# A change to a kernel

A Trainium2 kernel in Tile. Each change is traced through the code before it is run; then its result is given, and at the end why.

## The inputs

From the reference program:

~~~python
D_MODEL = 1024
BATCH = 1
SEQ = 512
DEPTH = 2
GRID_W = 64
CTX_LEN = 256
SSD_HEADS = 16
SSD_HEAD_DIM = 64
SSD_INNER = SSD_HEADS * SSD_HEAD_DIM
SSD_GROUPS = 2
SSD_STATE = 128
SSD_CONV = 5
SSD_CHUNK = 128
SSD_XBC = SSD_INNER + 2 * SSD_GROUPS * SSD_STATE
HG_HEADS = 8
HG_DK = 128
HG_DV = D_MODEL // HG_HEADS
HG_INNER_K = HG_HEADS * HG_DK
HG_INNER_V = HG_HEADS * HG_DV
HG_CHUNK = 64
IN_SIZES = (SSD_INNER, SSD_XBC, 2 * SSD_HEADS, HG_INNER_K, 2 * HG_INNER_K, HG_INNER_V, HG_INNER_V)
IN_TOTAL = sum(IN_SIZES)
MIX_OUT = SSD_INNER + HG_INNER_V
CONF_KERNEL = 31
D_FF = 2816
FFN_CONV = 3
N_EVEN = (DEPTH + 1) // 2
N_ODD = DEPTH // 2
ALPHA = (2 * DEPTH) ** 0.25
BETA = (8 * DEPTH) ** -0.25
EPS = 1e-5
F32 = jnp.float32
_first_inputs = first_inputs
_narrow_inputs = first_inputs
DEPTH_2 = 1
HEAD_DIM = 64
NSA_HEADS = 6
NSA_KV_HEADS = 2
NSA_GROUP = NSA_HEADS // NSA_KV_HEADS
RWKV_HEADS = 4
MOBA_HEADS = 6
D_NSA = NSA_HEADS * HEAD_DIM
CMP_LEN = 32
BIG = 1e9
def setup_inputs(seed=0):
    out = dict(first_inputs(seed))
    for name, value in second_inputs(seed + 1).items():
        if name != "x":
            out[name + "_2"] = value
    return out
def setup_inputs(seed=0):
    import zlib
    import numpy as np
    out = dict(_drawn_inputs(seed))
    spreads = {}
    factors = {'ssd_d': 8.0, 'nsa_cmp_pos_2': 2.858}
    for name, (base, spread) in spreads.items():
        noise = np.random.default_rng([zlib.crc32(name.encode()), seed]).standard_normal(out[name].shape)
        drawn = base * np.exp(spread * noise) if base else spread * noise
        out[name] = jnp.asarray(drawn.astype(out[name].dtype))
    for name, factor in factors.items():
        out[name] = (out[name] * factor).astype(out[name].dtype)
    return out
~~~

## The kernel

This version passes the check below. Parts that the changes do not touch are left out, as marked.

~~~python
import math
from contextlib import ExitStack, nullcontext
import itertools
import numpy as np
import concourse.bass as bass
import concourse.tile as tile
from concourse import mybir
F32 = mybir.dt.float32
F32R = mybir.dt.float32r
I32 = mybir.dt.int32
AF = mybir.ActivationFunctionType
OP = mybir.AluOpType
AX = mybir.AxisListType
P = 128
T = 512
TC = 256
D = 1024
KD = 8
# ... lines 19 to 35 left out
class Pack:
    def __init__(self):
        self.parts, self.at, self.n = [], {}, 0
    def add(self, name, a):
        self.at[name] = (self.n, a.shape[1])
        self.parts.append(a)
        self.n += a.shape[1]
def lay_out(i):
# ... lines 44 to 61 left out
    pk.add("cb1", _cols(i["conf_b1"][0]))
# ... lines 63 to 127 left out
    return out, pk.at
class Norm:
# ... lines 130 to 153 left out
    def tile(self, n, s, piv=(), free=False):
        K, nc = self.K, self.nc
        self.s.append(s)
        if self.mean:
            if n == 0:
                self.sh = sh = self.pool.tile([P, T], F32R, name="sh") if self.pool else K.t("sh", F32R)
                nc.scalar.copy(sh, s)
                pp = K.x("pp")
                nc.tensor.matmul(pp, K.mean128, sh, start=True, stop=True)
                self.piv = K.t("pv")
                nc.scalar.copy(self.piv, pp)
                for t in piv:
                    nc.gpsimd.tensor_sub(t, t, self.piv)
            if not free:
                nc.vector.tensor_sub(s, s, self.piv)
        q = K.t("q")
        nc.scalar.activation(q, s, AF.Square)
        G = nc.gpsimd
        if self.mean:
            self.plain(0, s, n)
        self.plain(3, q, n)
        if self.gb:
            self.weighed(1, s, n, 1)
            self.weighed(2, s, n, 2)
            self.weighed(4, q, n, 1)
# ... lines 179 to 231 left out
    def stats(self, h):
# ... lines 233 to 237 left out
        if not self.mean:
            nc.scalar.activation(ms, st[:, :, 3], AF.Sqrt, bias=K.epsc[:, self.eps:self.eps + 1], scale=1.0 / D)
# ... lines 240 to 244 left out
        nc.scalar.activation(ms, ms, AF.Sqrt, bias=K.epsc[:, self.eps:self.eps + 1])
# ... lines 246 to 248 left out
        if self.gb:
# ... lines 250 to 258 left out
            nc.scalar.activation(rs, v2, AF.Sqrt, bias=self.c[:, 2:3], scale=1.0 / D)
# ... lines 260 to 270 left out
class Kern:
    def __init__(self, tc, ins, out, at, es, dbg=None):
        self.tc, self.nc, self.i, self.out, self.at, self.es = tc, tc.nc, ins, out, at, es
# ... lines 274 to 286 left out
    def pool(self, name, bufs, space=None, es=None, **kw):
# ... lines 288 to 291 left out
    def col(self, name, j=0, n=1):
        o, cnt = self.at[name]
        return self.pk[:, o + j:o + j + n]
    def consts(self):
        nc, cst = self.nc, self.cst
        npk = sum(v[1] for v in self.at.values())
# ... lines 298 to 328 left out
    def wload(self, src, n, parts=1):
        nc = self.nc
        raw = self.wp.tile([P, 1024], F32, name="wraw", tag="wraw", bufs=3)
        nc.sync.dma_start(raw[:, :n] if parts == 1 else raw[:, :n].rearrange("p (a c) -> p a c", a=parts), src)
        wh = self.wp.tile([P, 1024], F32R, name="wh", tag="wh", bufs=3)
        wl = self.wp.tile([P, 1024], F32R, name="wl", tag="wl", bufs=3)
        if self.soon:
            self.soon -= 1
            for s in (slice(0, n // 2), slice(n // 2, n)):
                nc.scalar.copy(wh[:, s], raw[:, s])
                nc.vector.tensor_sub(wl[:, s], raw[:, s], wh[:, s])
            return wh, wl
        nc.scalar.copy(wh[:, :n], raw[:, :n])
        c = n * self.LO_DVE // 8
        nc.vector.tensor_sub(wl[:, :c], raw[:, :c], wh[:, :c])
        nc.gpsimd.tensor_sub(wl[:, c:n], raw[:, c:n], wh[:, c:n])
        return wh, wl
    def acc(self):
        return self.psa.tile([P, 512], F32, name="acc", tag="acc", bufs=5)
    def mm3(self, acc, wh, wl, xh, xl, first, last):
        mm = self.nc.tensor.matmul
        mm(acc, wl, xh, start=first, stop=False)
        mm(acc, wh, xh, start=False, stop=False)
        mm(acc, wh, xl, start=False, stop=last)
    def dense(self, w, n, kt, xh, xl, group=1, hook=None):
        accs = [self.acc() for _ in range(group)]
        for k0 in range(0, kt, 8):
            k1 = min(kt, k0 + 8)
            ws = []
            for g in range(group):
                ws.append(self.ready.pop() if self.ready else
                          self.wload(w[n + g, :, k0:k1].rearrange("p k c -> p (k c)"), (k1 - k0) * P))
            for k in range(k0, k1):
                for g in range(group):
                    wh, wl = ws[g]
                    s = slice((k - k0) * P, (k - k0 + 1) * P)
                    self.mm3(accs[g], wh[:, s], wl[:, s], xh[k], xl[k], k == 0, k == kt - 1)
            if hook:
                hook()
        return accs
# ... lines 369 to 376 left out
    def t(self, name, dt=F32):
        return self.tmp.tile([P, T], dt, name=name, tag="t", bufs=8)
# ... lines 379 to 388 left out
    def head_load(self, ws):
        r = []
        for i, w in enumerate(ws):
            self.soon = i in self.SOON_H
            r.append((self.acc(), *self.wload(w.rearrange("p k c -> p (k c)"), KD * P)))
        self.soon = 0
        return r
    def ahead(self, w):
        self.soon = self.SOON
        self.ready.append(self.wload(w.rearrange("p k c -> p (k c)"), KD * P))
# ... lines 399 to 406 left out
    def tail(self, norm, w, kt, xh, xl, resid, fin, nt, nxt=(), hook=None):
        ws, rs = {}, []
        for h, hs in enumerate(self.halves()):
            for n in range(KD - nt, KD):
                a = self.acc()
                for k0 in range(0, kt, 8):
                    k1 = min(kt, k0 + 8)
                    if h == 0:
                        self.soon = n in self.SOON_T
                        ws[n, k0] = self.wload(w[n, :, k0:k1].rearrange("p k c -> p (k c)"), (k1 - k0) * P)
                    wh, wl = ws[n, k0]
# ... lines 418 to 439 left out
    def post_ln(self, norm, ab, g, b):
        nc = self.nc
        o = {}
        def fin(h, hs, rs, ns=range(KD)):
# ... lines 444 to 449 left out
            for n in ns:
# ... lines 451 to 454 left out
                nc.scalar.activation(t, s, AF.Identity, bias=B[:, n:n + 1], scale=A[:, n:n + 1])
# ... lines 456 to 460 left out
    def post_ln_rms(self, norm, g, b, gname):
        nc = self.nc
        o = {}
        def fin(h, hs, rs, ns=range(KD)):
# ... lines 465 to 468 left out
            for n in ns:
# ... lines 470 to 472 left out
                nc.scalar.activation(s, s, AF.Identity, bias=b[:, n:n + 1], scale=g[:, n:n + 1])
# ... lines 474 to 585 left out
    def fuse_mod(self, name, g, b, scale, shift):
        nc = self.nc
        ab = self.cst.tile([P, 16], F32, name=name)
        nc.vector.tensor_mul(ab[:, 0:8], g, scale)
        nc.vector.tensor_mul(ab[:, 8:16], b, scale)
        nc.vector.tensor_add(ab[:, 8:16], ab[:, 8:16], shift)
        return ab[:, 0:8], ab[:, 8:16]
    def modulated_inputs(self, first):
# ... lines 594 to 610 left out
        def modulate(half):
            for k in range(4 * half, 4 * half + 4):
                for a, h, l in ((0, xh, xl), (1, ch, cl)):
                    r = land[k][a]
                    sc, sh = [self.hm[2 * b + half][:, a, k % 4:k % 4 + 1] for b in (1, 0)]
                    if a == 0:
                        nc.scalar.activation(r, r, AF.Identity, scale=sc, bias=sh)
# ... lines 618 to 642 left out
    def dense2(self, w, n, m=P, lat=True, ctx=True):
        wh, wl = self.wload(w[n].rearrange("p k c -> p (k c)"), KD * m)
# ... lines 645 to 655 left out
    def x(self, name="x", shape=(P, T)):
        return self.aux.tile(list(shape), F32, name=name, tag="x")
# ... lines 658 to 669 left out
    def ssd_dt(self, products):
        nc, sp = self.nc, self.ssdp
        N = T + TC
        M = 48
# ... lines 674 to 679 left out
        self.ws = sp.tile([P, 6, M], F32, name="ws")
# ... lines 681 to 683 left out
        bias = self.col("dt_bias")[:M]
        xp = self.xbcp
        v = xp.tile([P, N], F32, name="dtv", tag="xbc", bufs=4)[:M]
        nc.vector.tensor_scalar(v[:, :T], a[:M], bias, None, op0=OP.add)
        nc.vector.tensor_scalar(v[:, T:], c[:M, :TC], bias, None, op0=OP.add)
# ... lines 689 to 691 left out
        nc.scalar.activation(e, e, AF.Exp, scale=-1.0)
# ... lines 693 to 712 left out
        at = sp.tile([P, 6, M], F32, name="at")
        for src, dst in ((v, self.dtt), (al, at)):
# ... lines 715 to 732 left out
        for q in range(6):
            mm(pw[:, q, F], self.cm("gt"), at[:, q, F], start=True, stop=q != 4)
            if q == 4:
                mm(pw[:, q, F], ones, at[:, 5, F], start=False, stop=True)
            mm(pw[:, q, B], self.cm("lt"), at[:, q, B], start=True, stop=q != 5)
            if q == 5:
                mm(pw[:, q, B], ones, at[:, 4, B], start=False, stop=True)
        for q in range(4):
            mm(pw[:, 6 + q, F], self.cm("le"), at[:, q, F], start=True, stop=True)
            mm(pw[:, 6 + q, B], self.cm("ge"), at[:, q, B], start=True, stop=True)
        pd = self.x("pd", (P, 4, M))
        for q in range(4):
            mm(pd[:, q], ones, at[:, q], start=True, stop=True)
        for s in (F, B):
            nc.scalar.activation(self.ws[:, :, s], pw[:, 0:6, s], AF.Exp)
            nc.scalar.activation(self.wy[:, :, s], pw[:, 6:10, s], AF.Exp)
            nc.scalar.activation(self.dec[:, :, s], pd[:, :, s], AF.Exp)
            nc.vector.tensor_mul(self.ws[:, :, s], self.ws[:, :, s], self.dtt[:, :, s])
    def conv1(self, j, lat, ctx):
        nc = self.nc
        o = self.xbcp.tile([P, T + TC], F32, name="xbc", tag="xbc", bufs=4)
        for ps, o0, n in ((lat, 0, T), (ctx, T, TC)):
# ... lines 755 to 757 left out
            nc.scalar.activation(a, ps[:, :n], AF.Identity, bias=self.col("scb", j), scale=self.col("scw", 2 * 12 + j))
# ... lines 759 to 764 left out
    def ssd_inputs(self, g, sp):
# ... lines 766 to 777 left out
        pc = self.x("pcb")
        for q in range(4):
            s = slice(q * P, (q + 1) * P)
            nc.tensor.matmul(pc[:, s], bT[:, s], cT[:, s], start=True, stop=True)
        cb = sp.tile([P, T], F32, name="cb")
        nc.scalar.copy(cb, pc)
# ... lines 784 to 794 left out
    def ssd_group(self, g):
# ... lines 796 to 804 left out
        for d in range(2):
            pS = self.x("pS")
            for a, q in enumerate((4, 5)):
                xw = self.t("xw")
                nc.vector.tensor_mul(h3(xw), h3(xs[:, q]), self.heads(self.ws, q, d, g))
# ... lines 810 to 812 left out
        def chunk(n, d):
# ... lines 814 to 819 left out
            if n < 3:
                xw = self.t("xw")
                nc.vector.tensor_mul(h3(xw), h3(xs[:, q]), self.heads(self.ws, q, d, g))
# ... lines 823 to 833 left out
        for h in range(8):
            ws = []
            for d in range(2):
# ... lines 837 to 842 left out
                for q in range(4):
                    s = slice(q * P, (q + 1) * P)
                    nc.scalar.activation(e[:, s], pr[:, s], AF.Exp, bias=self.pcol[:, q, r:r + 1], scale=(1.0, -1.0)[d])
                    nc.vector.scalar_tensor_tensor(e[:, s], e[:, s], self.dtt[:, q, r:r + 1], cb[:, s], op0=OP.mult,
                                                   op1=OP.mult)
                ws.append(e)
# ... lines 849 to 852 left out
            w = ws[0]
            nc.vector.tensor_add(w, w, ws[1])
# ... lines 855 to 861 left out
    def ssd_z(self, g, tile):
        nc = self.nc
        acc = [self.acc() for _ in range(4)]
        for k in range(0, KD, 2):
            wh, wl = self.wload(self.i["wz"][g, k // 2].rearrange("p k c -> p (k c)"), 1024)
# ... lines 867 to 880 left out
    def ssd_out(self, g):
# ... lines 882 to 891 left out
        for j in range(4):
# ... lines 893 to 896 left out
            nc.scalar.activation(o, pt, AF.Identity, scale=self.col("ssd_nw", 4 * g + j))
# ... lines 898 to 905 left out
    def alt(self, t, first):
        def at(m, o=0, n=T):
            step = (T if first == 0 else -T) + m
            return bass.AP(tensor=t.tensor, offset=t.offset + first * T + o,
                           ap=[t.ap[0], [2 * m, n // (2 * m)], [step, 2], [1, m]])
        return at
    def hg_v(self, hp):
        nc = self.nc
        acc = [self.acc() for _ in range(3)]
        tgt = [acc[q // 2][:, (q % 2) * 256:(q % 2) * 256 + 256] for q in range(6)]
        ws = [self.wload(self.i["wv"][hp, a].rearrange("p k c -> p (k c)"), 1024) for a in range(2)]
        for q in range(6):
            h, l = (self.xh, self.xl) if q < 4 else (self.ch, self.cl)
            t = slice((q % 4) * P, (q % 4 + 1) * P)
            for k in range(KD):
                wh, wl = ws[k // 4]
# ... lines 922 to 931 left out
    def hg_in(self, h):
# ... lines 933 to 935 left out
        for d in range(2):
            a, c = yield from self.dense2(i["wf"], 8 * d + h)
            nc.scalar.activation(f[:, d], a, AF.Sigmoid)
            nc.scalar.activation(kk[:, d], a, AF.Sigmoid, scale=-1.0)
            nc.scalar.activation(fc[:, d], c[:, :TC], AF.Sigmoid)
            nc.scalar.activation(kc[:, d], c[:, :TC], AF.Sigmoid, scale=-1.0)
# ... lines 942 to 947 left out
    def hg_head(self, h):
# ... lines 949 to 953 left out
        for d in range(2):
            sp = gp.tile([P, TC], F32, name="sp", bufs=1)
            rev = lambda a, o: bass.AP(tensor=a.tensor, offset=a.offset + o, ap=[a.ap[0], [-1, TC - 1]])
# ... lines 957 to 979 left out
        A = gp.tile([P, 4, P], F32, name="A", bufs=1)
# ... lines 981 to 1002 left out
        while m <= 64:
# ... lines 1004 to 1009 left out
            def half(t, o0, o1, e=m):
                return bass.AP(tensor=t.tensor, offset=t.offset + o0, ap=[t.ap[0], [T + o1 - o0, 2], [2 * m, np_], [1, m]])
            def sib(o0, o1):
                st = tv.ap[1][0]
                return bass.AP(tensor=tv.tensor, offset=tv.offset + o0,
# ... lines 1015 to 1143 left out
        self.drain(s)
        esg.close()
        self.mix_es = es, eso
    LAST_EVERY = 1.6
    FIRST = 4
    def mix_split(self, k):
        nc = self.nc
        op, bufs = (self.outp, 7) if k < 15 else (self.outq, 1)
        y = self.yc[k]
        if k < 12:
            y = op.tile([P, T], F32, name="yr", bufs=2)
            nc.sync.dma_start(y, self.ycd[:, k])
        a = self.mxh[k] if k < 8 else op.tile([P, T], F32R, name="yh", tag="yh", bufs=bufs)
        b = self.mxl[k] if k < 8 else op.tile([P, T], F32R, name="yl", tag="yl", bufs=bufs)
        nc.scalar.copy(a, y)
        self.lo(b, y, a)
        self.yh.append(a)
        self.yl.append(b)
    def mix_first(self, raw):
        w = self.i["wmo"]
        self.mxh, self.mxl = self.new_hl()
        self.yh, self.yl, self.mix_pre = [], [], []
        st = self.ada_steps([self.ada_rest(1, q, raw) for q in range(self.FILL_FIRST)])
        for k in range(3):
            self.mix_split(k)
        for n in range(self.FIRST):
            a = self.acc()
            self.mix_pre.append(a)
            for k0 in (0, 8):
                k1 = min(k0 + 8, 15)
                wh, wl = self.wload(w[n, :, k0:k1].rearrange("p k c -> p (k c)"), (k1 - k0) * P)
                for k in range(k0, k1):
                    if n == 0 and k + 3 < 15:
                        self.mix_split(k + 3)
                    s = slice((k - k0) * P, (k - k0 + 1) * P)
                    self.mm3(a, wh[:, s], wl[:, s], self.yh[k], self.yl[k], k == 0, False)
                    if k % 2:
                        next(st, 0)
                    yield 0.65
        for _ in st:
            pass
    def mix_out(self):
        nc = self.nc
        es = ExitStack()
        A, B = self.fuse_mod("ab0", self.col("lng00", 0, 8), self.col("lnb00", 0, 8), self.mcol(0, 4), self.mcol(0, 3))
        self.resp = self.pool("resp", 1, reuse_waits="tile")
        self.outq = self.pool("outq", 1, es=es, reuse_waits="tile")
        w, F = self.i["wmo"], self.FIRST
        wh, wl = self.wload(w[0:F, :, 15].rearrange("n p c -> p n c"), F * P, F)
        self.mix_split(15)
        yh, yl = self.yh, self.yl
        for n, a in enumerate(self.mix_pre):
            s = slice(n * P, (n + 1) * P)
            self.mm3(a, wh[:, s], wl[:, s], yh[15], yl[15], False, True)
        norm = Norm(self, 1, 0)
        ap = self.pool("adap", 1, es=es, reuse_waits="tile")
        raw = lambda: ap.tile([P, T], F32, name="adaraw", bufs=4)
        st = self.ada_steps([self.ada_rest(1, q, raw) for q in range(self.FILL_FIRST, self.FILL_MIX)])
        hook = lambda: [next(st, None) for _ in range(2)]
        xt = self.res()
        nc.scalar.dma_start(xt, self.i["x"][:, KD - 1])
        for n in range(KD - 1):
            pd = self.mix_pre[n] if n < F else self.dense(w, n, 16, yh, yl, hook=hook)[0]
            s = self.res()
            nc.scalar.dma_start(s, self.i["x"][:, n])
            nc.vector.scalar_tensor_tensor(s, pd, self.mcol(0, 2)[:, n:n + 1], s, op0=OP.mult, op1=OP.add)
            norm.tile(n, s, [xt])
        def resid(n, a, h, hs):
            nc.vector.scalar_tensor_tensor(xt[:, hs], a, self.mcol(0, 2)[:, n:n + 1], xt[:, hs], op0=OP.mult, op1=OP.add)
            return xt
        def ab():
            for _ in st:
                pass
            return A, B
        fin = self.post_ln(norm, ab, self.col("lng00", 0, 8), self.col("lnb00", 0, 8))
        (xh, xl), pre = self.tail(norm, self.i["wmo"], 16, yh, yl, resid, fin, 1,
                                  [self.i["wup0"][n] for n in (KF, 0, KF + 1, 1)], hook)
        es.close()
        for e in self.mix_es[::-1]:
            e.close()
        return norm.s, xh, xl, pre
    TAPS_PE = (0, 0, 0, 0, 0, 0, 31, 31)
    TAPS_POOL = (9, 10, 10, 10, 10, 10, 0, 0)
    DG_BUFS = 76
    DG_FROM = 40
    def conformer(self, xh, xl, x, pre):
        nc = self.nc
        es = ExitStack()
        cp = self.pool("confp", 1, es=es, reuse_waits="tile")
        w1 = self.i["wc1"]
        norm = Norm(self, 1, 2, pool=cp)
        c15 = 15
        o128 = self.t("o128")[:, :P]
        nc.gpsimd.memset(o128, -1.0 / 128)
        less = cp.tile([P, P], F32R, name="less")
        nc.scalar.copy(less, o128)
        UB = 5
        us = []
        for a in range(UB):
            up = cp.tile([P, T + 30], F32, name=f"up{a}")
            nc.gpsimd.memset(up[:, :c15], 0.0)
            nc.gpsimd.memset(up[:, c15 + T:], 0.0)
            us.append(up)
        wlo = cp.tile([P, 248], F32, name="wlo")
        whr = cp.tile([P, 248], F32R, name="whr")
        nc.scalar.copy(whr, self.col("cdw", 0, 248))
        nc.vector.tensor_sub(wlo, self.col("cdw", 0, 248), whr)
        cvs = [cp.tile([P, T], F32, name="cv", bufs=KD) for _ in range(KD)]
        w = lambda j, n: self.col("cdw", j * 8 + n)
        dgs, uhl = {}, {}
        def diag(n, j):
            dgs[n, j] = o = []
            for v in (w(j, n), wlo[:, j * 8 + n:j * 8 + n + 1]):
                d = cp.tile([P, P], F32R, name="dg", bufs=self.DG_BUFS)
                nc.scalar.activation(d, self.ident, AF.Identity, scale=v)
                o.append(d)
        def tap(pc, n, j, s, f):
            uh, ul = uhl[n]
            d = dgs[n, j]
            nc.tensor.matmul(pc, d[0], ul[:, s], start=f, stop=False)
            nc.tensor.matmul(pc, d[0], uh[:, s], start=False, stop=False)
            nc.tensor.matmul(pc, d[1], uh[:, s], start=False, stop=False)
        seq = [c for n in range(KD) for c in (8 + n, n)]
        ws = dict(zip(seq[3:], self.ready))
        self.ready = []
        def weights(i):
            if i < len(seq) and seq[i] not in ws:
                ws[seq[i]] = self.wload(w1[seq[i]].rearrange("p k c -> p (k c)"), KD * P)
        def inputs():
            accs = {}
            for i, c in enumerate(seq):
                if i < 3:
                    accs[c] = pre.pop(0)
                else:
                    weights(i)
                    weights(i + 1)
                    accs[c] = acc = self.acc()
                    wh, wl = ws[c]
                    for k in range(KD):
                        if k == 4:
                            weights(i + 2)
                        s = slice(k * P, (k + 1) * P)
                        self.mm3(acc, wh[:, s], wl[:, s], xh[k], xl[k], k == 0, k == KD - 1)
                        yield
                if i % 2:
                    n = i // 2
                    g = self.t("gate")
                    nc.scalar.activation(g, accs[8 + n], AF.Sigmoid, bias=self.col("cb1", 8 + n))
                    up = us[n % UB]
                    nc.vector.scalar_tensor_tensor(up[:, c15:c15 + T], accs[n], self.col("cb1", n), g, op0=OP.add,
                                                   op1=OP.mult)
                    if self.TAPS_PE[n]:
                        uhl[n] = uh, ul = [cp.tile([P, T + 30], F32R, name=f"u{a}", bufs=2) for a in "hl"]
                        nc.scalar.copy(uh, up)
                        (nc.vector if n == KD - 1 else nc.gpsimd).tensor_sub(ul, up, uh)
                    built.append(n)
            while True:
                yield
        def conv(n):
            up = us[n % UB]
            at = lambda j: up[:, j:j + T]
            pc = self.x("pc")
            np_ = self.TAPS_POOL[n]
            nv = 31 - np_
            free = n > 1
            pl = None
            for j in range(nv):
                if j == 0 and not free:
                    nc.vector.tensor_scalar(pc, at(j), w(j, n), None, op0=OP.mult)
                else:
                    if j == 0:
                        nc.tensor.matmul(pc, less, norm.sh, start=True, stop=True)
# ... lines 1316 to 1327 stand in the diff
            yield
        order = [(n, j) for n in range(KD) if self.TAPS_PE[n] for j in range(31)]
        built = []
        def steps():
            for n in range(KD):
                if self.TAPS_PE[n]:
                    continue
                while n not in built:
                    yield
                yield from conv(n)
        def more(n):
            for _ in range(n):
                if order:
                    diag(*order.pop(0))
        st = steps()
        for i, _ in enumerate(inputs()):
            if len(built) == KD:
                break
            next(st, 0)
            if i >= self.DG_FROM and len(dgs) < self.DG_BUFS // 2:
                more(1)
        more(self.DG_BUFS // 2 - len(dgs))
        hs = self.halves()
        whole = [n for n in range(KD - 1) if self.TAPS_PE[n]]
        for n in whole:
            pc = self.x("pc")
            for j in range(31):
                tap(pc, n, j, slice(j, j + T), j == 0)
                more(1)
                next(st, 0)
            nc.tensor.matmul(pc, less, norm.sh, start=False, stop=True)
            nc.scalar.activation(cvs[n], pc, AF.Identity, bias=self.col("cdb", n))
        for _ in st:
            pass
        for n in whole:
            norm.tile(n, cvs[n], free=True)
        n = KD - 1
        rs = []
        pc = self.x("pc")
        for h in range(2):
            for j in range(31):
                tap(pc[:, hs[h]], n, j, slice(hs[h].start + j, hs[h].start + j + 256), j == 0)
            nc.tensor.matmul(pc[:, hs[h]], less, norm.sh[:, hs[h]], start=False, stop=True)
            nc.vector.tensor_scalar(cvs[n][:, hs[h]], pc[:, hs[h]], self.col("cdb", n), None, op0=OP.add)
            norm.half(n, cvs[n], h)
            rs.append(norm.stats(h))
        hh, hl = self.new_hl()
        w2 = self.i["wc2"]
        hd = self.head_load([w2[n] for n in range(3)])
        for h, hs in enumerate(self.halves()):
            R, MR = rs[h]
            for n in range(KD):
                s = norm.s[n][:, hs]
                nc.vector.tensor_mul(s, s, R)
                nc.vector.tensor_sub(s, s, MR)
                nc.scalar.activation(s, s, AF.Silu, bias=self.col("clb", n), scale=self.col("clg", n))
                nc.scalar.copy(hh[n][:, hs], s)
                nc.vector.tensor_sub(hl[n][:, hs], s, hh[n][:, hs])
            self.head(hd, hh, hl, h)
        self.ahead(w2[3])
        pre = [a[0] for a in hd]
        es.close()
        A, B = self.fuse_mod("ab1", self.col("lng10", 0, 8), self.col("lnb10", 0, 8), self.mcol(1, 4), self.mcol(1, 3))
        nt = self.NT
        norm = Norm(self, nt, 0)
        def resid(n, a, h, hs):
            nc.vector.scalar_tensor_tensor(x[n][:, hs], a, self.mcol(1, 2)[:, n:n + 1], x[n][:, hs], op0=OP.mult,
                                           op1=OP.add)
            return x[n]
        for n in range(KD - nt):
            pd = pre.pop(0) if pre else self.dense(w2, n, KD, hh, hl)[0]
            s = x[n]
            nc.vector.scalar_tensor_tensor(s, pd, self.mcol(1, 2)[:, n:n + 1], x[n], op0=OP.mult, op1=OP.add)
            norm.tile(n, s, x[KD - nt:])
        fin = self.post_ln(norm, lambda: (A, B), self.col("lng10", 0, 8), self.col("lnb10", 0, 8))
        (xh, xl), pre = self.tail(norm, w2, KD, hh, hl, resid, fin, nt, [self.i["wup1"][n] for n in (KF, 0, KF + 1, 1)])
        return norm.s, xh, xl, pre
    def rsqrt(self, pool, o, v, scale, eps):
        V = self.nc.vector
        n = v.shape[-1]
        w = pool.tile([P, 2, n], F32, name=f"rsq{n}", bufs=1)
        x, t = w[:, 0, :n], w[:, 1, :n]
        V.tensor_scalar(x, v, scale, eps, op0=OP.mult, op1=OP.add)
        V.tensor_scalar(o.bitcast(I32), x.bitcast(I32), -0.5, 1597463007.0, op0=OP.mult, op1=OP.add)
        for _ in range(3):
            V.scalar_tensor_tensor(t, o, -0.5, o, op0=OP.mult, op1=OP.mult)
            V.tensor_mul(t, t, x)
            V.scalar_tensor_tensor(o, t, 1.5, o, op0=OP.add, op1=OP.mult)
    RW_EVERY = (13.0, 1.6)
    ATT_FILL = 2.2
    SIDE = 1
    OUTY = 3
    WO_SHARE = 0.55
    def rwkv_begin(self):
        nc, rp = self.nc, self.rwp
        self.lora = rp.tile([P, 256], F32, name="lora")
        nc.scalar.dma_start(self.lora, self.i["lora"])
        self.omu = rp.tile([P, 7], F32, name="omu")
        nc.vector.tensor_scalar(self.omu, self.col("rmu", 0, 7), -1.0, 1.0, op0=OP.mult, op1=OP.add)
        self.oka = rp.tile([P, 2], F32, name="oka")
        nc.vector.tensor_scalar(self.oka, self.col("rka", 0, 2), -1.0, 1.0, op0=OP.mult, op1=OP.add)
        self.wc = rp.tile([P, 2, 8], F32, name="wc")
        self.rwx = rp.tile([P, T], F32, name="rwx")
        self.rwmix(self.rwx, 6)
        nc.scalar.activation(self.rwx[0:32], self.rwx[0:32], AF.Tanh)
        nc.scalar.activation(self.rwx[64:128], self.rwx[64:128], AF.Sigmoid)
    def rwmix(self, o, j):
        nc = self.nc
        ps = self.pre.pop(0) if self.pre else self.dense(self.i["wrw"], j, KD, self.xh, self.xl)[0]
        nc.scalar.activation(o, ps, AF.Identity, scale=self.omu[:, j:j + 1])
        nc.vector.scalar_tensor_tensor(o[:, 1:], ps[:, :T - 1], self.col("rmu", j), o[:, 1:], op0=OP.mult, op1=OP.add)
    def rwkv_prep(self, hp):
        nc, rp = self.nc, self.rwp
        mm = nc.tensor.matmul
        V, G = nc.vector, nc.gpsimd
        W2 = 0.606531
        ar = rp.tile([P, 2, T], F32, name=f"ar{hp}")
        k = rp.tile([P, T], F32, name=f"kt{hp}")
        v = rp.tile([P, T], F32, name=f"bv{hp}")
        bt = rp.tile([P, T], F32, name=f"bt{hp}")
        r = ar[:, 1]
        for o, j in ((k, 2 + hp), (r, hp), (v, 4 + hp)):
# ... lines 1450 to 1456 left out
        nc.scalar.activation(lw, p1, AF.Sigmoid, bias=self.col("rw0", hp))
        a = self.t("a")
        nc.scalar.activation(a, p2, AF.Sigmoid, bias=self.col("ra0", hp))
# ... lines 1460 to 1464 left out
        nc.scalar.activation(sq, k, AF.Square, scale=self.col("rkk", hp))
# ... lines 1466 to 1479 left out
        nc.scalar.activation(ex, cu, AF.Exp, scale=-W2)
        nc.scalar.activation(bt, cu, AF.Exp, scale=W2)
        nc.scalar.activation(ar[:, 0], lw, AF.Exp, scale=-W2)
# ... lines 1483 to 1659 left out
    def att_ft(self, j, nm):
        nc = self.nc
        ps = self.acc()
        wh, wl = self.wload(self.i["wat"][j].rearrange("p k c -> p (k c)"), 1024)
# ... lines 1664 to 1693 left out
    def att_tok(self, part):
# ... lines 1695 to 1702 left out
        for k in range(0, KD, kk):
            wh, wl = self.wload(self.i[f"wtk{part}"][0, k // kk].rearrange("p k c -> p (k c)"), kk * n)
# ... lines 1705 to 1714 left out
        for q in range(4):
            if part == 0:
                for n in range(3):
                    nc.scalar.copy(self.vm[n][:, q], acc[q][:, n * P:n * P + P])
                nc.scalar.activation(self.gt[:, q], acc[q][:, 384:], AF.Sigmoid)
            else:
                nc.scalar.copy(self.vt[:, q], acc[q])
    def compress_in(self, is_v, src):
# ... lines 1723 to 1725 left out
        for g in range(2):
# ... lines 1727 to 1729 left out
            for a in range(2):
                zi = bass.AP(tensor=z.tensor, offset=z.offset + 16 * a, ap=[z.ap[0], [2, 8], [16, 31]])
# ... lines 1732 to 1773 left out
    def att_unit(self, tb, qk, one, v, gate, out, add=False):
# ... lines 1775 to 1797 left out
        for j in range(2):
# ... lines 1799 to 1801 left out
            nc.scalar.activation(e, ps[j], AF.Exp, bias=mx[:, j:j + 1], scale=0.125, accum_out=sm[:, j:j + 1])
# ... lines 1803 to 1805 left out
        if gate is not None:
            nc.vector.tensor_mul(sm, sm, gate)
# ... lines 1808 to 1835 left out
    def att_cmp(self, tb, out, add):
# ... lines 1837 to 1839 left out
        for g in range(2):
# ... lines 1841 to 1855 left out
            nc.scalar.activation(e[:, :96], e[:, :96], AF.Exp, scale=0.125)
# ... lines 1857 to 1878 left out
    def att_norm(self, j, tbs, yas):
# ... lines 1880 to 1887 left out
        if tbs[0] == 3:
            nc.scalar.activation(ss, ss, AF.Sqrt, bias=self.epsc[:, 1:2], scale=1.0 / 64)
# ... lines 1890 to 1893 left out
        for a, (tb, ya) in enumerate(zip(tbs, yas)):
# ... lines 1895 to 1900 left out
            for c in range(3):
                h, l = self.y2[5 * j + c]
                g = self.col(("nog", "mog")[j], c)
                nc.scalar.activation(h[:, ts], p[:, c * P:(c + 1) * P], AF.Copy, scale=g)
# ... lines 1905 to 1999 left out
    def wout_half(self, h):
# ... lines 2001 to 2003 left out
        for n in range(KD):
            wh, wl = self.wload(self.i["wo2"][n].rearrange("p k c -> p (k c)"), KD * P)
# ... lines 2006 to 2085 left out
    def glu_ffn(self, x, xh, xl, pre):
# ... lines 2087 to 2092 left out
        for j in range(KF):
# ... lines 2094 to 2096 left out
            nc.scalar.activation(a, pg, AF.Identity, bias=self.col("gcb", j), scale=self.col("gcw", 2 * KF + j))
# ... lines 2098 to 2111 left out
        for n in range(KD - nt):
# ... lines 2113 to 2115 left out
            nc.scalar.activation(x[n], x[n], AF.Identity, scale=self.col("fin", n))
# ... lines 2117 to 2128 left out
    def ffn(self, l, xh, xl, x, pre, m5, g, b, ab, nxt, fill=()):
# ... lines 2130 to 2135 left out
        def post(j, pg, pv):
# ... lines 2137 to 2139 left out
            nc.scalar.activation(a, pg, AF.Identity, bias=self.col(f"fcb{l}", j), scale=self.col(f"fcw{l}", 4 * KF + j))
# ... lines 2141 to 2207 left out
def kernel(**inputs):
    import concourse.bacc as _bacc
    from concourse.bass_utils import run_bass_kernel_spmd as _run
    arrays, at = lay_out(inputs)
# ... lines 2212 to 2215 left out
    with tile.TileContext(nc) as tc:
        with ExitStack() as es:
            Kern(tc, ins, out, at, es).run()
# ... lines 2219 to 2221 left out
~~~

## The check

Each version is built for the chip and then run in the instruction-level simulator with its race detector on. The run must end, and the outputs must be finite and agree with the reference within bounds. A version can fail by a data race, a semaphore race, a deadlock, NaN or inf, wrong values, a read of memory that it has not written, or a refusal by the build. The simulator fills memory that was never written with NaN and refuses most reads of bytes that still belong to an earlier tile. Tile gives a tile its slot at its first write; tiles of one tag take their slots in the order in which the code first writes them, while other ready work may be reordered; a deadlock over slots is found when the kernel is built.

## Change 1, to the kernel above

~~~diff
--- before.py
+++ after.py
@@ -1316,12 +1316,11 @@
                     nc.vector.scalar_tensor_tensor(pc, at(j), w(j, n), pc, op0=OP.mult, op1=OP.add)
                 k0, k1 = j * np_ // nv, (j + 1) * np_ // nv
                 for k in range(k0, k1):
-                    t = cp.tile([P, T], F32, name="ptap", bufs=4)
-                    nc.scalar.activation(t, at(nv + k), AF.Copy, scale=w(nv + k, n))
                     if pl is None:
-                        pl = t
+                        pl = cp.tile([P, T], F32, name="ptap", bufs=2)
+                        nc.gpsimd.tensor_scalar(pl, at(nv + k), w(nv + k, n), None, op0=OP.mult)
                     else:
-                        nc.gpsimd.tensor_add(pl, pl, t)
+                        nc.gpsimd.scalar_tensor_tensor(pl, at(nv + k), w(nv + k, n), pl, op0=OP.mult, op1=OP.add)
                 yield
             nc.vector.scalar_tensor_tensor(cvs[n], pc, self.col("cdb", n), pl, op0=OP.add, op1=OP.add)
             norm.tile(n, cvs[n], free=free)
~~~

### Trace

1. The diff has one hunk, inside `conv(n)`.
   (a) The per-tap tile `t` (tag "ptap", `bufs=4`) goes, and with it the ScalarE `activation(t, at(nv + k), AF.Copy, scale=...)`.
   (b) `pl` becomes its own tile, tag "ptap", `bufs=2`, `[P, 512]` F32, first written by `nc.gpsimd.tensor_scalar`.
   (c) The later taps become `nc.gpsimd.scalar_tensor_tensor(pl, at(nv + k), w(nv + k, n), pl, ...)`, in place on `pl`.
   No PSUM tile, semaphore or DMA is altered.

2. Tap schedule. For n=0, `np_` is 9 and `nv` is 22.
   - j=0 gives k0=0, k1=0. j=1 gives 0 and 18//22=0. j=2 gives 0 and 27//22=1, so k=0 runs and makes `pl`.
   - Middle, j=11: 99//22=4 and 108//22=4, no tap. j=12: 4 and 117//22=5, so k=4.
   - Last, j=21: 189//22=8 and 198//22=9, so k=8.
   - Tap index `nv + k` runs 22 to 30, and `at(30)` is `up[:, 30:542]` in a 542-column tile.
   For n=1 to 5, `np_` is 10 and `nv` is 21; the last trip gives k=9 and tap 30. All 31 taps are covered once and `pl` is never None at the closing line. Tiles 6 and 7 have `TAPS_PE` 31, so `steps()` skips them.

3. Is `pl` ever read before it is written? The first tap writes all 512 columns with `tensor_scalar`, and only later taps and the closing line read them. `w(...)` is a column of the packed "cdw", already read under that name by the old activation. The pads of `up` are set by two memsets, and its middle by the gate STT in `inputs()`. `while n not in built: yield` puts that write earlier in the code than `conv(n)`.

4. Slots. Each conv now uses one "ptap" tile, six in all on two slots. n=0 takes slot 0 and n=1 slot 1; n=2 needs the `pl` of n=0 released, whose last reader is `scalar_tensor_tensor(cvs[n], pc, ..., pl, ...)`. That line is written before `conv(2)` starts, since `yield from conv(n)` runs the convs in sequence. n=5 waits on n=3 in the same way. No wait points forward, so no slot cycle appears. The pool shrinks by two tiles of 2 KiB per partition.

5. Can `us[0]` be overwritten by tile 5 before the Pool has read tile 0? The reads of `at(nv + k)` stand at the same points of the code as the removed activations; only the engine differs. Tile tracks the write-after-read on `up` and adds the wait between VectorE's gate STT and the Pool.

6. In-place chains on the Pool. The Trainium skill's GPSIMD page warns that consecutive Pool instructions do not order the eight Q7 cores when one reads partitions that another core wrote. Here each core reads and writes its own 16 partitions of `pl` at the same offsets, with no partition shift. The old `tensor_add(pl, pl, t)` had the same shape, and Tile emits the dependencies besides.

7. Values. The old form rounded the product on ScalarE and then added in fp32; the new one does mult, then add. Products and tap order are unchanged, so any difference is rounding. The PSUM operand `pc` stays with VectorE and no Pool operand is PSUM.

8. Legality of the new operands on this engine. `tensor_scalar` has one SBUF tensor and a `[P,1]` fp32 scalar. `scalar_tensor_tensor` needs two tensor streams plus a pointer scalar on the Pool. Does any printed line already issue that form there? Every printed `scalar_tensor_tensor` is on `nc.vector` or on `V = self.nc.vector`; the printed Pool compute is `memset`, `tensor_sub` and `tensor_add`. Some Pool lines are left out. The skill's GPSIMD page names memset, tensor_copy, tensor_tensor, tensor_reduce and iota; it does not say whether the Pool accepts this fused op. The passing code spends a ScalarE instruction and a four-slot tile per tap to feed a plain Pool add, which is what one does where the fused op is unavailable on the Pool. This stays open and leans towards refusal.

9. Weighing. Indices, slots, ordering, written bytes and values all close. The one unclosed place is `nc.gpsimd.scalar_tensor_tensor`, reached with the second Pool tap of n=0. If the Pool does not take it, the build stops before anything is simulated; if it does, nothing else found would fail. The forecast is a build refusal, held with limited confidence, with a clean pass as the close alternative.

Verdict before the run: the build refuses it (chance of passing: 45 in 100).

### Result

The version was refused by the build.

~~~text
ValueError: I-10855: Engine Pool is invalid for TensorScalarPtr instruction. Must be DVE. A scalar_tensor_tensor runs only on the Vector engine (DVE), and the compiler refuses the program. Use nc.vector.scalar_tensor_tensor
  line 2202, in run: x, xh, xl, pre = self.conformer(xh, xl, x, pre)
  line 1345, in conformer: next(st, 0)
  line 1336, in steps: yield from conv(n)
  line 1323, in conv: nc.gpsimd.scalar_tensor_tensor(pl, at(nv + k), w(nv + k, n), pl, op0=OP.mult, op1=OP.add)
~~~

## Trying a fix

Step 8 found this: the message refuses Pool for `nc.gpsimd.scalar_tensor_tensor` at line 1323, naming TensorScalarPtr. The repair must keep multiply and add on Pool, so the form splits into `tensor_scalar`, which line 1321 already built there, and the earlier `tensor_add`.

~~~diff
--- before.py
+++ after.py
@@ -1321,5 +1321,7 @@
                         nc.gpsimd.tensor_scalar(pl, at(nv + k), w(nv + k, n), None, op0=OP.mult)
                     else:
-                        nc.gpsimd.scalar_tensor_tensor(pl, at(nv + k), w(nv + k, n), pl, op0=OP.mult, op1=OP.add)
+                        t = cp.tile([P, T], F32, name="ptmp", bufs=2)
+                        nc.gpsimd.tensor_scalar(t, at(nv + k), w(nv + k, n), None, op0=OP.mult)
+                        nc.gpsimd.tensor_add(pl, pl, t)
                 yield
             nc.vector.scalar_tensor_tensor(cvs[n], pc, self.col("cdb", n), pl, op0=OP.add, op1=OP.add)
~~~

Both Pool forms get past the builder: the first tap's `tensor_scalar` ran before the refusal, and `tensor_add(pl, pl, t)` stood in the passing kernel. Two "ptap" and two "ptmp" tiles take the 8 KiB per partition of the old four. Each `t` is released by the add right after it, so no slot cycle arises. The product and the sum are as before up to rounding. What remains is a later refusal of the Pool multiply or a hidden ordering fault, both unlikely. Chance of passing: 90 in 100.

The patched version passed the check.

The run confirms that Pool takes `tensor_scalar` and `tensor_add` for every tap that `TAPS_POOL` gives it, and that two "ptap" and two "ptmp" slots suffice; it was not run on a chip. Before the refusal the first tap's `tensor_scalar` had only been accepted by the builder; it had not run. The patch removes the refused call and keeps those taps' multiply off ScalarE; the add was on Pool before the change too. It gives up the fused call and the two tiles that the change had saved. The printed lines show no other place to mend.

## Why change 1 failed

The rule is the builder's own: `scalar_tensor_tensor` is accepted on VectorE alone, whatever its operands. Before the change ScalarE formed each product and Pool ran only the plain `tensor_add(pl, pl, t)`, so no fused call reached Pool. For n=0 the first Pool tap falls at j=2 and takes the `pl is None` branch; the second, at j=4 (45//22 = 2), is the first to reach the refused line.

On a chip. The build refuses this version, so no program exists and nothing reaches a chip.

The trace in hindsight. The forecast of a refusal was right, and step 8 decided it: it found every printed `scalar_tensor_tensor` on `nc.vector` or `V` and left the point "open and leans towards refusal". Step 9 placed the stop at "the second Pool tap of n=0", which holds.

Step 8 rests partly on a guess from the old code's design, "which is what one does where the fused op is unavailable on the Pool"; the refusal settles that doubt. The fused form itself was never simulated. The patched version did run with `pl` on two slots, as step 4 reasons, and with the products formed on Pool.

To carry over. When a change moves elementwise work to Pool, check each new operation against the engines that the builder allows for it: by this message, `scalar_tensor_tensor` is Vector only, while `tensor_scalar` and `tensor_add` on Pool pass in this kernel.
